# A change to a kernel

A Trainium2 kernel in Tile. Each change is traced through the code before it is run; then its result is given, and at the end why.

## The inputs

From the reference program:

~~~python
D_MODEL = 1024
BATCH = 1
SEQ = 256
DEPTH = 2
HEAD_DIM = 64
RET_HEADS = 4
FOX_HEADS = 4
RWKV_HEADS = 4
RET_W = RET_HEADS * HEAD_DIM
FOX_W = FOX_HEADS * HEAD_DIM
RWKV_W = RWKV_HEADS * HEAD_DIM
RET_CHUNK = 128
FOX_BLOCK = 128
ROPE_BASE = 10000.0
DECAY_LORA = 64
AAA_LORA = 64
GATE_LORA = 128
N_BRANCH = 3
D_FF = -(-(8 * D_MODEL) // (3 * 256)) * 256
NORM_EPS = 1e-6
RET_GN_EPS = 1e-5
RWKV_GN_EPS = 64e-5
RET_COLS = 4 * RET_W
FOX_COLS = 3 * FOX_W + FOX_HEADS
RWKV_COLS = 3 * RWKV_W + DECAY_LORA + AAA_LORA + GATE_LORA
GATE_COLS = N_BRANCH * D_MODEL
IN_COLS = RET_COLS + FOX_COLS + RWKV_COLS + GATE_COLS
GRID_W = 64
NQ_A = 4
NKV_A = 2
NQ_B = 4
NKV_B = 2
NH_C = 4
NQ_D = 4
NKV_D = 2
DIFF_DIM = HEAD_DIM // 2
BRANCH_W = 4 * HEAD_DIM
D_MIX = 4 * BRANCH_W
D_IN = (2 * NQ_A + 2 * NKV_A) * HEAD_DIM + (2 * NQ_B + 2 * NKV_B) * HEAD_DIM + 4 * NH_C * HEAD_DIM + (2 * NQ_D + 2 * NKV_D) * 2 * DIFF_DIM
Q_BLOCK = 128
WINDOW = 128
NA_KH = 8
NA_KW = 16
EPS = 1e-6
def setup_inputs(seed=0):
    out = dict(first_inputs(seed))
    for name, value in second_inputs(seed + 1).items():
        if name != "x":
            out[name + "_2"] = value
    return out
def setup_inputs(seed=0):
    import zlib
    import numpy as np
    out = dict(_drawn_inputs(seed))
    spreads = {}
    factors = {'ret_gn': 5.982,
     'fox_q_norm': 8.0,
     'fox_k_norm': 8.0,
     'rwkv_k_k': 8.0,
     'rwkv_k_a': 5.208,
     'rwkv_gn': 5.814,
     'norm_g_2': 6.055,
     'qn_a_2': 8.0,
     'kn_a_2': 8.0,
     'sink_b_2': 8.0,
     'rpb_c_2': 8.0,
     'lam_k1_2': 2.983,
     'lam_q2_2': 6.989,
     'lam_k2_2': 8.0,
     'subln_d_2': 8.0,
     'final_g_2': 2.783}
    for name, (base, spread) in spreads.items():
        noise = np.random.default_rng([zlib.crc32(name.encode()), seed]).standard_normal(out[name].shape)
        drawn = base * np.exp(spread * noise) if base else spread * noise
        out[name] = __import__('jax').numpy.asarray(drawn.astype(out[name].dtype))
    for name, factor in factors.items():
        out[name] = (out[name] * factor).astype(out[name].dtype)
    return out
~~~

## The kernel

This version passes the check below. Parts that the changes do not touch are left out, as marked.

~~~python
import heapq
import math
from collections import defaultdict
from contextlib import ExitStack
import numpy as np
import concourse.bass as bass
import concourse.tile as tile
from concourse import mybir
F32 = mybir.dt.float32
F32R = mybir.dt.float32r
I32 = mybir.dt.int32
AF = mybir.ActivationFunctionType
ALU = mybir.AluOpType
AX = mybir.AxisListType
PSUM = bass.MemoryType.PSUM
P = 128
S = 256
D = 1024
KT = D // P
L = 2
HD = 64
D_FF = 2816
NFF = D_FF // P
CH = 1024
CHMAX = CH
SPLIT = 2
RW_BUFS = {"r1": 5, "sh": 2, "krs": 2, "s1": 1, "s2": 1, "s3": 2, "s5": 5, "cp": 2, "df": 1, "sel": 1, "xe": 1, "pd": 2, "st": 3}
T2_BUFS = {"t1k": 2, "t2k": 3, "t4k": 3, "s384": 3, "v": 2, "sg": 1}
NEG = -1e30
REUSE = "tile"
BRANCHES = "DAB"
NORM_EPS = 1e-6
E_HALF = math.exp(-0.5)
RET0, FOX0, RWK0, GAT0 = 0, 1024, 1796, 2820
RW_PERM = np.concatenate([
# ... lines 36 to 38 left out
GQ = np.concatenate([np.arange(h * HD, (h + 1) * HD) for h in (0, 2, 1, 3)])
def _constants():
    p = np.arange(P)
    c = {}
    c["ident"] = np.eye(P)
    c["ones"] = np.ones((P, P))
    c["bones"] = (p[:, None] // 64 == p[None, :] // 64).astype(np.float64)
    c["bones2"] = (p[:, None] // 64 == np.arange(2)[None, :]).astype(np.float64)
# ... lines 47 to 54 left out
    c["id64"] = s[:, None] == t[None, :]
    lg = np.log1p(-np.exp2(-5.0 - np.arange(4)))
    i = np.arange(S)
    dq = np.exp(lg[None, :] * i[:, None])
    dk = np.exp(-lg[None, :] * i[:, None]) * 0.125
    dec = np.concatenate([dq, dk], axis=1)
    c["decay"] = np.concatenate([dec[:P], dec[P:]], axis=1)
    low = np.where(p[None, :] >= p[:, None], 0.0, NEG)
    c["mask3"] = np.concatenate([low, np.zeros((P, P)), low.T], axis=1)
    def tab(pos, inv):
        ang = (pos.astype(np.float32)[:, None] * inv.astype(np.float32)[None, :]).astype(np.float32)
        return np.cos(ang.astype(np.float64)), np.sin(ang.astype(np.float64))
    def full(parts):
        cs = np.concatenate([np.concatenate([a, a], axis=1) for a, _ in parts], axis=1)
        sn = np.concatenate([np.concatenate([-b, b], axis=1) for _, b in parts], axis=1)
        return [np.concatenate([z[:P], z[P:]], axis=1) for z in (cs, sn)]
    def inv(d):
        return np.power(np.float32(10000.0), -(np.arange(0, d, 2).astype(np.float32) / np.float32(d)))
# ... lines 73 to 77 left out
def _slices(widths):
    out, o = {}, 0
    for n, w in widths:
        out[n] = (o, w)
        o += w
    return out, o
C_W = [("ident", 128), ("ones", 128),
# ... lines 85 to 88 left out
C_SL, C_N = _slices(C_W)
C_CUT = {"main": (0, C_SL["bones"][0]), "one": (C_SL["bones"][0], C_SL["cosax"][0]), "two": (C_SL["mask3"][0], C_N)}
# ... lines 91 to 93 left out
LORA_N = 512
P2_W = [("normg", 8), ("qn", 64), ("kn", 64), ("sink", 4), ("lam", 128), ("subln", 64)]
P2_SL, P2_N = _slices(P2_W)
def stream1_sizes():
    e = [CH] * 8
    e += [CH] * 8
    e += [CH] * 4 + [520] * 4
    e += [CH] * (8 + 2) + [CH, CH, CH // 2] * 8 + [CH] * (8 + 44)
    e += [CH, 896, 896] * 8
    return e
def stream2_sizes(last):
    e = [CH] * (12 + 8 + 4 + 2)
    return e + ([CH] * 8 if last else [768] * 8 + [CH] * 2)
MARGIN = 1.75
URGENCY = 0.6
SWITCH = 95
BULK = ("mm", "sr_")
ENGINES = ("PE", "Activation", "DVE", "Pool", "SP")
LATENCY = {
# ... lines 113 to 118 left out
def _width(ap):
    return math.prod(c for _, c in ap.ap[1:])
# ... lines 121 to 140 left out
def _kind(entry):
    i = entry[0]
    return i.ins[1].dtype, i.ins[1].ap[0][1], i.is_transpose, _width(i.outs[0]) > 128
# ... lines 144 to 193 left out
    def early(q, head):
        return q in code[head[0]][4] if isinstance(q, str) else q < head[0] or q in head[2]
# ... lines 196 to 222 left out
def arrange(tc):
    code, first, pool = _traced(tc)
    follow = _runs(code)
    after, onstart, blocked = defaultdict(list), defaultdict(list), defaultdict(list)
# ... lines 227 to 245 left out
    def offer(k):
        for g in opens[k]:
            if len(free[g]) < opens[k].count(g):
                blocked[g].append(k)
                return
            ready[k] = max(ready[k], sorted(free[g])[opens[k].count(g) - 1])
        heapq.heappush(future[code[k][1]], (ready[k], k))
    def release(q, t):
        ready[q] = max(ready[q], t)
        wait[q] -= 1
        if not wait[q]:
            offer(q)
# ... lines 258 to 295 left out
    for e in ENGINES:
        for a, b in zip(order[e], order[e][1:]):
            tc.add_manual_dep(code[b][0], code[a][0].name, mybir.DependencyInfo(
                mybir.DependencyClass.NoSync, mybir.DependencyReason.DATA), reason="order")
def build(tc, A, out):
    nc = tc.nc
    ctx = ExitStack()
    with ctx:
        _body(tc, nc, ctx, A, out)
    arrange(tc)
def _body(tc, nc, ctx, A, out):
    V, ACT, G, PE = nc.vector, nc.scalar, nc.gpsimd, nc.tensor
    MUL, ADD, SUB, MAX = ALU.mult, ALU.add, ALU.subtract, ALU.max
    main = ctx.enter_context(tc.tile_pool(name="main", bufs=1))
    wraw = ctx.enter_context(tc.tile_pool(name="wraw", bufs=3))
    wsp = ctx.enter_context(tc.tile_pool(name="wsp", bufs=3))
    small = ctx.enter_context(tc.tile_pool(name="small", bufs=4))
    psm = ctx.enter_context(tc.tile_pool(name="psm", bufs=3, space=PSUM))
    pss = ctx.enter_context(tc.tile_pool(name="pss", bufs=3, space=PSUM))
    psr = ctx.enter_context(tc.tile_pool(name="psr", bufs=2, space=PSUM))
    p1t = main.tile([P, P1_N], F32, name="p1t", tag="par", bufs=2)
    nc.scalar.dma_start(out=p1t, in_=A["p1"][0])
    xT = main.tile([P, KT, S], F32, name="xT")
    cst = {}
    def load_const(n):
        a, b = C_CUT[n]
        t = main.tile([P, b - a], F32, name=f"cst_{n}", tag="cst_main" if n == "main" else "cst")
        nc.sync.dma_start(out=t, in_=A["cst"][:, a:b])
        cst.pop("one", None)
        cst[n] = (t, a, b)
    def C(n):
        o, w = C_SL[n]
        for t, a, b in cst.values():
            if a <= o < b:
                return t[:, o - a:o - a + w]
    def copy(eng, o, i):
        if eng is ACT:
            ACT.copy(out=o, in_=i)
        else:
            eng.tensor_copy(o, i)
    cursor = {"i": 0, "off": 0, "src": None, "sizes": None}
    ahead = []
    def open_stream(src, sizes):
        cursor.update(i=0, off=0, src=src, sizes=sizes)
    def chunk():
        return ahead.pop(0) if ahead else load_chunk()
    def load_chunk(parts=1, between=None):
        e = cursor["sizes"][cursor["i"]]
        o = cursor["off"]
        cursor["i"] += 1
        cursor["off"] += P * e
        raw = wraw.tile([P, CHMAX], F32, name="raw", tag="raw")
        hi = wsp.tile([P, CHMAX], F32R, name="whi", tag="whi", bufs=3)
        lo = wsp.tile([P, CHMAX], F32R, name="wlo", tag="wlo")
        src = cursor["src"][o:o + P * e].rearrange("(p e) -> p e", p=P)
        for i in range(parts):
            sl = slice(i * e // parts, (i + 1) * e // parts)
            nc.sync.dma_start(out=raw[:, sl], in_=src[:, sl])
            n = SPLIT // parts
            for j in range(n):
                sj = slice(sl.start + j * (sl.stop - sl.start) // n, sl.start + (j + 1) * (sl.stop - sl.start) // n)
                ACT.copy(out=hi[:, sj], in_=raw[:, sj])
                V.tensor_sub(lo[:, sj], raw[:, sj], hi[:, sj].bitcast(F32))
            if between is not None and i == 0:
                between()
        return hi[:, :e], lo[:, :e]
    def mm3(ps, a, b, first, last):
        (ah, al), (bh, bl) = a, b
        PE.matmul(ps, lhsT=ah, rhs=bh, start=first, stop=False)
        PE.matmul(ps, lhsT=ah, rhs=bl, start=False, stop=False)
        PE.matmul(ps, lhsT=al, rhs=bh, start=False, stop=last)
    def wide(out, lhsT, rhs, first, last):
        for m in range(2):
            ms = slice(m * 64, (m + 1) * 64)
            PE.matmul(out[ms], lhsT=lhsT[:, ms], rhs=rhs, start=first, stop=last)
    def fm_tile(ps, xop):
        fm_tiles([ps], xop, KT)
    def fm_tiles(pst, xop, cut):
        chs = [[z.rearrange("p (k m) -> p k m", k=KT) for z in chunk()] for _ in pst]
        for ks in (range(cut), range(cut, KT)):
            for ps, ch in zip(pst, chs):
                for k in ks:
                    mm3(ps, (ch[0][:, k], ch[1][:, k]), (xop[0][:, k], xop[1][:, k]), k == 0, k == KT - 1)
    def tm_block(pst, xop, n, kper):
        for c0 in range(0, KT, kper):
            ch = [z.rearrange("p (k m) -> p k m", k=kper) for z in chunk()]
            for kk in range(kper):
                k = c0 + kk
                for tt in range(2):
                    tsl = slice(tt * P, (tt + 1) * P)
                    mm3(pst[tt][:, :n], (xop[0][:, k, tsl], xop[1][:, k, tsl]), (ch[0][:, kk], ch[1][:, kk]),
                        k == 0, k == KT - 1)
    def mmt(name="mm"):
        return psm.tile([P, 512], F32, name=name, tag="mm")
    def smt(name="sm"):
        return pss.tile([P, 512], F32, name=name, tag="sm")
    class Tags:
        def __init__(self, pool, bufs):
            self.pool, self.bufs = pool, bufs
        def tile(self, shape, dt, name, tag):
            return self.pool.tile(shape, dt, name=name, tag=tag, bufs=self.bufs[tag])
    def srt(name="sr"):
        return psr.tile([P, 512], F32, name=name, tag="sr")
    def sm(shape, name, dt=F32):
        return small.tile([P] + list(shape), dt, name=name, tag=f"s_{name}_{int(np.prod(shape))}", bufs=2)
    def rsqrt(src, n, name, scale=1.0, eps=None, floor=None):
        ms = sm([n], name + "ms")
        if floor is not None:
            V.tensor_scalar(ms, src, floor, None, op0=MAX)
        else:
            V.tensor_scalar(ms, src, scale, eps, op0=MUL, op1=ADD)
        iv = sm([n], name + "iv", I32)
        V.tensor_scalar(iv, ms.bitcast(I32), 1, None, op0=ALU.logical_shift_right)
        y = sm([n], name + "y0", I32)
        V.tensor_scalar(y, iv, -1.0, float(0x5F3759DF), op0=MUL, op1=ADD)
        yf = y.bitcast(F32)
        h = sm([n], name + "h")
        V.tensor_scalar(h, ms, -0.5, None, op0=MUL)
        for it in range(3):
            a = sm([n], f"{name}a{it}")
            V.tensor_mul(a, yf, yf)
            b = sm([n], f"{name}b{it}")
            V.tensor_mul(b, a, h)
            y2 = sm([n], f"{name}y{it + 1}")
            V.scalar_tensor_tensor(out=y2, in0=b, scalar=1.5, in1=yf, op0=ADD, op1=MUL)
            yf = y2
        return yf
    def new_op(name):
        hi = main.tile([P, KT, S], F32R, name=name + "h", tag="oph")
        lo = main.tile([P, KT, S], F32R, name=name + "l", tag="opl")
        acc = main.tile([P, S], F32, name=name + "acc", tag="acc")
        return hi, lo, acc
    def square(k, acc):
        x = xT[:, k, :]
        if k == 0:
            ACT.activation(out=acc, in_=x, func=AF.Square)
        else:
            sq = small.tile([P, S], F32, name="sq", tag="sq", bufs=2)
            ACT.activation(out=sq, in_=x, func=AF.Square)
            (V if k >= KT - 2 else G).tensor_add(acc, acc, sq)
    def prep(k, gcol, op, sq=True):
        hi, lo, acc = op
        x = xT[:, k, :]
        ACT.activation(out=hi[:, k, :], in_=x, func=AF.Copy, scale=gcol)
        V.scalar_tensor_tensor(out=lo[:, k, :], in0=x, scalar=gcol, in1=hi[:, k, :].bitcast(F32), op0=MUL, op1=SUB)
        if sq and k > 0:
            square(k - 1, acc)
        if sq and k == KT - 1:
            square(k, acc)
    def residual(m, n, ps, gain, op, scale=0.5):
        xs = xT[:, m:m + n, :].rearrange("p a b -> p (a b)")
        V.scalar_tensor_tensor(out=xs, in0=ps, scalar=scale, in1=xs, op0=MUL, op1=ADD)
        for k in range(m, m + n):
            prep(k, gain(k), op)
    def halves(apart):
        if apart:
            return [srt()[:, 0:S] for _ in range(2)]
        ps = mmt()
        return [ps[:, j * S:(j + 1) * S] for j in range(2)] + [ps]
    def evacuate(m2, pst, gain, op):
        if len(pst) == 3:
            residual(2 * m2, 2, pst[2], gain, op)
        else:
            for j in range(2):
                residual(2 * m2 + j, 1, pst[j], gain, op)
    def rstd(op):
        acc = op[2]
        ps = smt("psr")
        for tt in range(2):
            PE.matmul(ps[:, tt:tt + 1], lhsT=acc[:, tt * P:(tt + 1) * P], rhs=ones[:, 0:1], start=True, stop=True)
        rc = rsqrt(ps[:, 0:2], 2, "rc", 1.0 / D, NORM_EPS)
        rcol = main.tile([P, 2], F32, name="rcol", tag="rcol", bufs=2)
        V.tensor_copy(rcol, rc)
        return rcol
    def rstd_rows(rcol):
        dg = small.tile([P, 2, P], F32, name="dg", tag="sq", bufs=2)
        for tt in range(2):
            V.tensor_scalar(dg[:, tt, :], ident, rcol[:, tt:tt + 1], None, op0=MUL)
        return dg
    def rstd_bc(dg):
        ps2 = smt("psb")
        PE.matmul(ps2[:, :S], lhsT=ones, rhs=dg.rearrange("p a b -> p (a b)"), start=True, stop=True)
        rbc = main.tile([P, S], F32, name="rbc", tag="rbc", bufs=1)
        ACT.copy(out=rbc, in_=ps2[:, :S])
        return rbc
    def bcast(ap, axis, shape):
        return ap.unsqueeze(axis).to_broadcast(shape)
    def rope(pool, qk, nh, cosn, sinn, nseg, tag):
        hd = HD // nseg // 2
        cs = C(cosn).rearrange("p (t d) -> p t d", t=2)
        sn = C(sinn).rearrange("p (t n u d) -> p t n u d", t=2, n=nseg, u=2)
        a = pool.tile([P, 2, nh, HD], F32, name="ropa", tag=tag)
        b = pool.tile([P, 2, nh, HD], F32, name="ropb", tag=tag)
        V.tensor_tensor(a, qk, bcast(cs, 2, [P, 2, nh, HD]), op=MUL)
# ... lines 490 to 496 left out
    def head_sumsq(pool, src, nh, tag):
        sq = pool.tile([P, 2, nh, HD], F32, name="hsq", tag=tag)
        ACT.activation(out=sq, in_=src, func=AF.Square)
        ss = sm([2 * nh], "hss")
        V.reduce_sum(out=ss.rearrange("p (t h) -> p t h", t=2), in_=sq, axis=AX.X)
        return ss
    def silu2(pool, ps, rcol, hrcol, tag, dst, tt):
        gs = pool.tile([P, S], F32, name="gs", tag=tag)
        th = pool.tile([P, S], F32, name="gth", tag=tag)
        ACT.activation(out=gs, in_=ps, func=AF.Copy, scale=rcol[:, tt:tt + 1])
        ACT.activation(out=th, in_=ps, func=AF.Tanh, scale=hrcol[:, tt:tt + 1])
        V.scalar_tensor_tensor(out=dst, in0=th, scalar=1.0, in1=gs, op0=ADD, op1=MUL)
    def to_fm(src):
        ps = smt("pfm")
        v = ps.rearrange("p (f t) -> p f t", f=2)
        for tt in range(2):
            for f in range(2):
                PE.transpose(v[:, f, tt * P:(tt + 1) * P], src[:, tt, f * P:(f + 1) * P], ident)
        return v
# ... lines 516 to 518 left out
        def tmp(name):
            return alloc(name).rearrange("p (g d) -> p g d", d=HD)
        s1 = sm([n], "s1")
        V.reduce_sum(out=s1, in_=y3, axis=AX.X)
# ... lines 523 to 525 left out
        V.tensor_tensor(yc, y3, bcast(mu, 2, shp), op=SUB)
        ACT.activation(out=sq, in_=yc, func=AF.Square)
        s2 = sm([n], "s2")
        V.reduce_sum(out=s2, in_=sq, axis=AX.X)
        r = rsqrt(s2, n, "ln", 1.0 / HD, eps)
        V.tensor_tensor(yn, yc, bcast(r, 2, shp), op=MUL)
        return yn
    def layer1(l, op, pp, nxt):
        def PR(n):
            o, w = P1_SL[n]
            return pp[:, o:o + w]
# ... lines 537 to 540 left out
        with lctx:
            mx = lctx.enter_context(tc.tile_pool(name=f"mx{l}", bufs=1))
            tctx = ExitStack()
            rw = Tags(lctx.enter_context(tc.tile_pool(name=f"rw{l}", bufs=2)), RW_BUFS)
            t2 = Tags(tctx.enter_context(tc.tile_pool(name=f"t2{l}", bufs=2)), T2_BUFS)
            def new_y(n):
                return [mx.tile([P, 2, S], F32R, name=f"y{n}{z}") for z in "hl"]
            gt = mx.tile([P, KT, S], F32, name="gt")
            yw, y0, y1 = new_y("w"), new_y("r"), new_y("f")
            steps = rwkv_part(l, PR, op, rw, yw)
            rcol, hrcol, rbc = next(steps)
            def rwkv(n=1):
                for _ in range(n):
                    next(steps, None)
            ret, fox = ret_part(PR, hop, rcol, hrcol, t2, y0), fox_part(PR, hop, rcol, t2, y1)
            for part in (ret, ret, ret, fox, fox, fox):
                next(part, None)
                rwkv()
            tctx.close()
            mc = lctx.enter_context(tc.tile_pool(name=f"mc{l}", bufs=1, reuse_waits=REUSE))
            mop = [mc.tile([P, KT, S], F32R, name=f"mop{z}") for z in "hl"]
            def gate(m2, gz):
                ps = mmt()
                for j in range(2):
                    fm_tile(ps[:, j * S:(j + 1) * S], hop)
                V.tensor_tensor(gz, ps.rearrange("p (j t) -> p j t", j=2), bcast(rbc, 1, [P, 2, S]), op=MUL)
                ACT.activation(out=gz, in_=gz, func=AF.Tanh, scale=0.5)
            def branch(ch, y):
                ps = mmt()
                for j in range(2):
                    for k in range(2):
                        mm3(ps[:, j * S:(j + 1) * S], (ch[0][:, j, k], ch[1][:, j, k]),
                            (y[0][:, k], y[1][:, k]), k == 0, k == 1)
                return ps
            def flat(t):
                return t.rearrange("p a b -> p (a b)")
# ... lines 577 to 579 left out
            for c in range(2):
                ch = [z.rearrange("p (m k n) -> p m k n", m=4, k=2) for z in chunk()]
                for m2 in range(2):
                    ps = branch([z[:, 2 * m2:2 * m2 + 2] for z in ch], y0)
                    gm = flat(gt[:, 4 * c + 2 * m2:4 * c + 2 * m2 + 2, :])
                    V.scalar_tensor_tensor(out=gm, in0=gm, scalar=1.0, in1=ps, op0=ADD, op1=MUL)
            for b, y in ((1, y1), (2, yw)):
                if b == 2:
                    rwkv(100)
                for m2 in range(4):
                    if b == 1:
                        rwkv()
                    gz = mc.tile([P, 2, S], F32, name="gz", tag="gz", bufs=2)
                    gate(m2, gz)
                    ps = branch([z.rearrange("p (m k n) -> p m k n", m=2, k=2) for z in chunk()], y)
                    ms = slice(2 * m2, 2 * m2 + 2)
                    gm, dm = flat(gz), flat(gt[:, ms, :])
                    V.scalar_tensor_tensor(out=gm, in0=gm, scalar=1.0, in1=ps, op0=ADD, op1=MUL)
                    if b == 1:
                        G.tensor_add(dm, dm, gm)
                        continue
                    mh, ml = flat(mop[0][:, ms, :]), flat(mop[1][:, ms, :])
                    V.tensor_add(dm, dm, gm)
                    ACT.copy(out=mh, in_=dm)
# ... lines 604 to 615 left out
        with tc.tile_pool(name=f"ff{l}", bufs=1) as ff, tc.tile_pool(name=f"ft{l}", bufs=3) as ft:
            ah = ff.tile([P, NFF, S], F32R, name="ah")
            al = ff.tile([P, NFF, S], F32R, name="al")
            rbc2 = None
            def act(i, pst):
                gu = ft.tile([P, 2, S], F32, name="gu")
# ... lines 622 to 626 left out
                th = ft.tile([P, S], F32, name="fth")
                ACT.activation(out=th, in_=gu[:, 0], func=AF.Tanh, scale=0.5)
                sg = ft.tile([P, S], F32, name="fsg")
                V.scalar_tensor_tensor(out=sg, in0=th, scalar=1.0, in1=gu[:, 0], op0=ADD, op1=MUL)
                af = ft.tile([P, S], F32, name="faf")
                G.tensor_mul(af, sg, gu[:, 1])
# ... lines 633 to 662 left out
    def ret_part(PR, hop, rcol, hrcol, t2, yop):
        ps = [mmt(), mmt()]
        tm_block(ps, hop, 512, 2)
        qk = t2.tile([P, 2, 8, HD], F32, name="rqk", tag="t4k")
        for tt in range(2):
            ACT.activation(out=qk[:, tt].rearrange("p h d -> p (h d)"), in_=ps[tt], func=AF.Copy, scale=rcol[:, tt:tt + 1])
        yield
        ps = [mmt(), mmt()]
        tm_block(ps, hop, 512, 2)
        v = t2.tile([P, 2, S], F32, name="rv", tag="v")
        sg = t2.tile([P, 2, S], F32, name="rsg", tag="sg")
        for tt in range(2):
            ACT.activation(out=v[:, tt], in_=ps[tt][:, 0:S], func=AF.Copy, scale=rcol[:, tt:tt + 1])
            silu2(t2, ps[tt][:, S:], rcol, hrcol, "t1k", sg[:, tt], tt)
        yield
        rot = rope(t2, qk, 8, "cos64", "sin64", 1, "t4k")
        G.tensor_tensor(rot, rot, bcast(C("decay").rearrange("p (t h) -> p t h", t=2), 3, [P, 2, 8, HD]), op=MUL)
        qT = t2.tile([P, 2, 2, S], F32, name="rqT", tag="t4k")
# ... lines 681 to 684 left out
        for h in range(4):
# ... lines 686 to 689 left out
            sT = t2.tile([P, 384], F32, name="rsT", tag="s384")
# ... lines 691 to 697 left out
        yn = layernorm(lambda n: t2.tile([P, 512], F32, name=n, tag="t2k"), po, 8, 1e-5)
        y = t2.tile([P, 2, S], F32, name="ry", tag="t2k")
# ... lines 700 to 703 left out
        for f in range(2):
            ACT.activation(out=yop[0][:, f], in_=pt[:, f], func=AF.Copy, scale=hg[:, f:f + 1])
            V.scalar_tensor_tensor(out=yop[1][:, f], in0=pt[:, f], scalar=hg[:, f:f + 1],
                                   in1=yop[0][:, f].bitcast(F32), op0=MUL, op1=SUB)
    def fox_part(PR, hop, rcol, t2, yop):
        ps = [mmt(), mmt()]
        tm_block(ps, hop, 512, 2)
        qk = t2.tile([P, 2, 8, HD], F32, name="fqk", tag="t4k")
        for tt in range(2):
            ACT.activation(out=qk[:, tt].rearrange("p h d -> p (h d)"), in_=ps[tt], func=AF.Copy, scale=rcol[:, tt:tt + 1])
        yield
        ps = [mmt(), mmt()]
        tm_block(ps, hop, 260, 2)
        v = t2.tile([P, 2, S], F32, name="fv", tag="v")
        f = sm([2, 4], "ff")
        for tt in range(2):
            ACT.activation(out=v[:, tt], in_=ps[tt][:, 0:S], func=AF.Copy, scale=rcol[:, tt:tt + 1])
            V.scalar_tensor_tensor(out=f[:, tt], in0=ps[tt][:, S:260], scalar=rcol[:, tt:tt + 1], in1=PR("fb"),
                                   op0=MUL, op1=ADD)
        nf = sm([2, 4], "nf")
        V.tensor_scalar(nf, f, -1.0, None, op0=MUL)
        af = sm([2, 4], "af")
        V.tensor_tensor(af, f, nf, op=MAX)
        ef = sm([2, 4], "ef")
        ACT.activation(out=ef, in_=af, func=AF.Exp, scale=-1.0)
        lf = sm([2, 4], "lf")
        ACT.activation(out=lf, in_=ef, func=AF.Ln, bias=1.0)
        mf = sm([2, 4], "mf")
        V.tensor_scalar(mf, f, 0.0, None, op0=ALU.min)
# ... lines 733 to 737 left out
        PE.matmul(pc[:, 4:8], lhsT=C("tri"), rhs=lgf[:, 1], start=True, stop=False)
        PE.matmul(pc[:, 4:8], lhsT=ones, rhs=lgf[:, 0], start=False, stop=True)
        ss = head_sumsq(t2, qk, 8, "t4k")
        r = rsqrt(ss, 16, "fr", 1.0 / HD, NORM_EPS)
        aug = t2.tile([P, 2, 8, 66], F32, name="aug", tag="t4k")
# ... lines 743 to 749 left out
        V.scalar_tensor_tensor(out=gc[0:66], in0=PR("gq")[0:66], scalar=0.125, in1=PR("gk")[0:66], op0=MUL, op1=MUL)
        qT = t2.tile([P, 2, 2, S], F32, name="fqT", tag="t4k")
        kT = t2.tile([P, 2, 2, S], F32, name="fkT", tag="t4k")
        for z, dst in ((0, qT), (1, kT)):
            for h2 in range(2):
# ... lines 755 to 759 left out
                if z:
                    ACT.activation(out=dd, in_=pt[0:66], func=AF.Copy, scale=gc[0:66])
                else:
                    V.tensor_copy(dd, pt[0:66])
# ... lines 764 to 767 left out
        def scores(h):
            sc = smt("fsc")
            pe = pes[h] = t2.tile([P, 384], F32, name="fpe", tag="s384")
# ... lines 771 to 775 left out
            for tt in range(2):
                V.tensor_tensor_reduce(out=pe[:, sl[tt]], in0=sc[:, sl[tt]], in1=fm[:, 256 - tt * P:], scale=1.0, scalar=-3e38,
                                       op0=ADD, op1=MAX, accum_out=mxv[:, tt:tt + 1])
            nm = sm([2], "fnm")
            V.tensor_scalar(nm, mxv, -1.0, None, op0=MUL)
            for tt in range(2):
                ACT.activation(out=pe[:, sl[tt]], in_=pe[:, sl[tt]], func=AF.Exp, bias=nm[:, tt:tt + 1],
                               accum_out=sums[:, tt, h:h + 1])
        def flip(h):
            pp = smt("fpp")
            for j in range(3):
                PE.transpose(pp[:, j * P:(j + 1) * P], pes[h][:, j * P:(j + 1) * P], ident)
            pTs[h] = t2.tile([P, 3, P], F32, name="fpT", tag="s384")
            copy(ACT if h % 2 else V, pTs[h].rearrange("p a b -> p (a b)"), pp[:, 0:384])
        def weigh(h):
            pT = pTs[h]
            vh = slice(h * HD, (h + 1) * HD)
            wide(po[:, h * HD:(h + 1) * HD], pT[:, 0], v[:, 0, vh], True, True)
            wide(po[:, S + h * HD:S + (h + 1) * HD], pT[:, 1], v[:, 0, vh], True, False)
            wide(po[:, S + h * HD:S + (h + 1) * HD], pT[:, 2], v[:, 1, vh], False, True)
# ... lines 796 to 804 left out
        y = t2.tile([P, 2, S], F32, name="fy", tag="t2k")
# ... lines 806 to 810 left out
    def rwkv_part(l, PR, op, rw, yop):
        hop = (op[0], op[1])
        def r1t(name, w=512):
            return rw.tile([P, 520], F32, name=name, tag="r1")[:, :w]
        def s3t(name):
            return rw.tile([P, 1536], F32, name=name, tag="s3")
        def s5t(name):
            return rw.tile([P, 1024], F32, name=name, tag="s5")
        def s1t(name):
            return rw.tile([P, 2176], F32, name=name, tag="s1")
        lora = s5t("lora")[:, :LORA_N]
        nc.sync.dma_start(out=lora, in_=A["lora"][l])
        wa2, g2 = lora[:, 0:256], lora[:, 256:512]
        par = sm([8], "par")
        V.tensor_scalar(par[:, 0:2], PR("w0"), 0.5, None, op0=MUL)
        V.tensor_scalar(par[:, 2:4], PR("a0"), 0.5, None, op0=MUL)
        V.tensor_scalar(par[:, 4:6], PR("ka"), 0.5, None, op0=MUL)
        V.tensor_scalar(par[:, 6:8], PR("ka"), -0.5, 1.0, op0=MUL, op1=ADD)
        hs = [slice(0, 64), slice(64, 128)]
        rm = C("rmask")
        def c8(t):
            return t.rearrange("p (g t) -> p g t", g=8)
        def zs(z):
            return slice(z * S, (z + 1) * S)
        sh = [rw.tile([P, S], F32, name="sh", tag="sh") for _ in range(2)]
        kS, rS = [rw.tile([P, 512], F32, name=n, tag="krs") for n in ("kS", "rS")]
        arv = s1t("arv")[:, :2048].rearrange("p (g s d) -> p g s d", g=8, s=4)
        pst = []
        rbc = None
        def shift(m):
            cp = rw.tile([P, S + 1], F32, name="cp", tag="cp")
            G.memset(cp[:, 0:1], 0.0)
            V.tensor_mul(cp[:, 1:S + 1], pst[m], rbc)
            df = rw.tile([P, S], F32, name="df", tag="df")
            G.tensor_sub(df, cp[:, 0:S], cp[:, 1:S + 1])
            mc = PR("mu")[:, m:m + 1]
            z, r = divmod(m - 2, 3)
            if m > 1 and r == 2:
                dst = arv[:, 4 * z:4 * z + 4, 1, :]
                V.scalar_tensor_tensor(out=dst, in0=df.rearrange("p (c t) -> p c t", c=4), scalar=mc,
                                       in1=cp[:, 1:S + 1].rearrange("p (c t) -> p c t", c=4), op0=MUL, op1=ADD)
                return
            dst = sh[m] if m < 2 else (kS, rS)[r][:, zs(z)]
            V.scalar_tensor_tensor(out=dst, in0=df, scalar=mc, in1=cp[:, 1:S + 1], op0=MUL, op1=ADD)
            if m == 0:
                ACT.activation(out=dst[0:64], in_=dst[0:64], func=AF.Tanh)
            elif m == 1:
                ACT.activation(out=dst, in_=dst, func=AF.Tanh, scale=0.5)
                V.tensor_scalar(dst, dst, 0.5, 0.5, op0=MUL, op1=ADD)
        pst += [srt()[:, 0:S] for _ in range(2)]
        fm_tiles(pst, hop, 6)
        rcol = rstd(op)
        dg = rstd_rows(rcol)
        hrcol = main.tile([P, 2], F32, name="hrcol", tag="hrcol", bufs=2)
        V.tensor_scalar(hrcol, rcol, 0.5, None, op0=MUL)
        for m in range(2, 8):
            if m % 2 == 0:
                ps = mmt()
            pst.append(ps[:, (m % 2) * S:(m % 2 + 1) * S])
            fm_tile(pst[m], hop)
            if m == 3:
                rbc = rstd_bc(dg)
                shift(0), shift(1)
            if m % 2:
                shift(m - 1), shift(m)
        yield rcol, hrcol, rbc
        th, sg = sh
        pw, pa, pg = srt("pw"), srt("pa"), srt("pg")
        for z in range(2):
            cs = slice(z * P, (z + 1) * P)
            PE.matmul(pw[:, zs(z)], lhsT=wa2[0:64, cs], rhs=th[0:64], start=True, stop=True)
        for z in range(2):
            cs = slice(z * P, (z + 1) * P)
            PE.matmul(pa[:, zs(z)], lhsT=wa2[64:128, cs], rhs=th[64:128], start=True, stop=True)
        for z in range(2):
            cs = slice(z * P, (z + 1) * P)
            PE.matmul(pg[:, zs(z)], lhsT=g2[:, cs], rhs=sg, start=True, stop=True)
        lw, ta, gF = r1t("lw"), r1t("ta"), r1t("gF")
        for z in range(2):
            ACT.activation(out=lw[:, zs(z)], in_=pw[:, zs(z)], func=AF.Tanh, scale=0.5, bias=par[:, z:z + 1])
        for z in range(2):
            ACT.activation(out=ta[:, zs(z)], in_=pa[:, zs(z)], func=AF.Tanh, scale=0.5, bias=par[:, 2 + z:3 + z])
        ACT.copy(out=gF, in_=pg)
        V.tensor_scalar(lw, lw, -0.5 * E_HALF, -0.5 * E_HALF, op0=MUL, op1=ADD)
        ACT.activation(out=lw, in_=lw, func=AF.Exp)
        yield
        Pe = c8(r1t("Pe", 520))
        G.memset(Pe[:, :, 0:1], 1.0)
        for g in range(8):
            V.tensor_tensor_scan(Pe[:, g, 1:65], lw[:, g * 64:(g + 1) * 64], ones[:, 0:64], 1.0, op0=MUL, op1=MUL)
        Pi, kkr, sq, k2 = [s5t(n)[:, :512] for n in ("Pi", "kkr", "kksq", "k2")]
        V.reciprocal(c8(Pi), Pe[:, :, 1:65])
        for z in range(2):
            V.tensor_scalar(kkr[:, zs(z)], kS[:, zs(z)], PR("kk")[:, z:z + 1], None, op0=MUL)
        ACT.activation(out=sq, in_=kkr, func=AF.Square)
        pq = srt("pq")
        for g in range(4):
            PE.matmul(pq[:, 2 * g:2 * g + 2], lhsT=sq[:, g * P:(g + 1) * P], rhs=C("bones2"), start=True, stop=True)
        rk8 = rsqrt(pq[:, 0:8], 8, "kk", floor=1e-24)
        rb = sq
        V.tensor_copy(c8(rb), bcast(rk8, 2, [P, 8, HD]))
        pb = srt("pkb")
        for g in range(4):
            PE.transpose(pb[:, g * P:(g + 1) * P], rb[:, g * P:(g + 1) * P], ident)
        yield
        kkn = kkr
        V.tensor_mul(kkn, kkr, pb)
        for z in range(2):
            V.tensor_scalar(k2[:, zs(z)], ta[:, zs(z)], par[:, 4 + z:5 + z], par[:, 6 + z:7 + z], op0=MUL, op1=ADD)
        V.tensor_mul(k2, k2, kS)
        bv = ta
        V.tensor_scalar(bv, ta, 0.5, 0.5, op0=MUL, op1=ADD)
        V.tensor_mul(bv, kkn, bv)
        rk = r1t("rkb")
        for z in range(2):
            V.scalar_tensor_tensor(out=rk[:, zs(z)], in0=rS[:, zs(z)], scalar=PR("rk")[:, z:z + 1], in1=k2[:, zs(z)], op0=MUL, op1=MUL)
        pn = srt("pbon")
        PE.matmul(pn, lhsT=C("bones"), rhs=rk, start=True, stop=True)
        bon = rk
        V.tensor_tensor(c8(bon), c8(pn), arv[:, :, 1, :], op=MUL)
        bk = s3t("bk").rearrange("p (g s d) -> p g s d", g=8, s=3)
        bh = s3t("bh").rearrange("p (g s d) -> p g s d", g=8, s=3)
        V.scalar_tensor_tensor(out=arv[:, :, 0, :], in0=c8(kkn), scalar=-1.0, in1=Pe[:, :, 0:64], op0=MUL, op1=MUL)
        ACT.copy(out=arv[:, :, 2, :], in_=arv[:, :, 0, :])
        V.tensor_mul(arv[:, :, 3, :], c8(rS), Pe[:, :, 1:65])
        V.tensor_tensor(bk[:, :, 0, :], c8(bv), c8(Pi), op=MUL)
        V.tensor_mul(bk[:, :, 1, :], c8(k2), c8(Pi))
        ACT.copy(out=bk[:, :, 2, :], in_=bk[:, :, 0, :])
        pcb = Pe[:, :, 64:65]
        pc8 = pcb.to_broadcast([P, 8, HD])
        for s in range(2):
            (G if s else V).tensor_tensor(bh[:, :, s, :], bk[:, :, s, :], pc8, op=MUL)
        ACT.copy(out=bh[:, :, 2, :], in_=bh[:, :, 0, :])
        rt, dpc = c8(r1t("rt")), c8(r1t("dpc"))
        ACT.copy(out=rt, in_=arv[:, :, 3, :])
        G.tensor_tensor(dpc, bcast(C("id64"), 1, [P, 8, HD]), pc8, op=MUL)
        yield
        gm = rw.tile([P, 2048], F32, name="gm", tag="s2").rearrange("p (z e c t) -> p z e c t", z=2, e=2, c=4)
        def GM(g, e):
            return gm[:, g // 4, e, g % 4]
        def pair(t, g, e):
            return t[hs[e], g, e:e + 2, :].rearrange("p s d -> p (s d)")
        for z in range(2):
            for e in range(2):
                pG = srt("pG")
                for c in range(4):
                    g = 4 * z + c
                    PE.matmul(pG[:, c * P:(c + 1) * P], lhsT=pair(bk, g, e), rhs=arv[hs[e], g, 2:4, :].rearrange("p s d -> p (s d)"),
                              start=True, stop=True)
                V.tensor_tensor(gm[:, z, e], pG.rearrange("p (c t) -> p c t", c=4), bcast(rm, 1, [P, 4, P]), op=MUL)
        yield
        X = s5t("X").rearrange("p (g t) -> p g t", g=8)
        uv, tbk = [s5t(n).rearrange("p (z e c t) -> p z e c t", z=2, e=2, c=4) for n in ("uv", "tbk")]
        ept = s5t("ept").rearrange("p (g t) -> p g t", g=8)
        G.memset(ept, 0.0)
        for z in range(2):
# ... lines 967 to 977 left out
        def UV(t, g, e):
            return t[:, g // 4, e, g % 4]
        yield
        dd = c8(r1t("dd"))
        sh4 = [64, 2, 4, 64]
        for e in range(2):
# ... lines 984 to 987 left out
        sel = rw.tile([P, 8, 16], F32, name="sel", tag="sel")
        V.reduce_sum(out=sel, in_=dd.rearrange("p g (i t) -> p g t i", i=4), axis=AX.X)
        ae = s1t("ae").rearrange("p (g t u) -> p g t u", g=8, u=17)
        xe = rw.tile([P, 8, 17], F32, name="xe", tag="xe")
# ... lines 992 to 996 left out
        for t in range(1, 16):
            pd = rw.tile([P, 8, 17], F32, name="pd", tag="pd")
# ... lines 999 to 1002 left out
        for g in range(8):
            for e in range(2):
                PE.matmul(px[hs[e], g * 64:(g + 1) * 64], lhsT=GM(g, e)[hs[1 - e], 0:64], rhs=UV(uv, g, e)[hs[1 - e]],
                          start=True, stop=True)
        V.tensor_copy(X[:, :, 64:128], c8(px))
        dT = s3t("dT")[:, :1024].rearrange("p (g t) -> p g t", g=8)
        V.tensor_tensor(dT.rearrange("p g (i t) -> p g i t", i=8), xe[:, :, 1:17].unsqueeze(2).to_broadcast([P, 8, 8, 16]),
# ... lines 1010 to 1012 left out
        def halves(lhs, rhs, name, use, transpose=False):
            for z in range(2):
                ps = srt(name)
                for c in range(4):
                    g = 4 * z + c
                    if transpose:
                        PE.transpose(ps[:, c * P:(c + 1) * P], lhs[:, g, :], ident)
                    else:
                        PE.matmul(ps[:, c * P:(c + 1) * P], lhsT=lhs[:, g, :], rhs=rhs[:, g, :], start=True, stop=True)
                use(z, ps.rearrange("p (c t) -> p c t", c=4))
        def zg(t, z):
            return t[:, 4 * z:4 * z + 4]
# ... lines 1025 to 1027 left out
        Y = X
        for it in range(3):
            Yn = s5t("Y").rearrange("p (g t) -> p g t", g=8)
            halves(mT, Y, "pY", lambda z, ps: V.tensor_add(zg(Yn, z), ps, zg(X, z)))
            Y = Yn
        yield
        W = c8(s3t("W")[:, :512])
        def take_u(z, ps):
            ACT.copy(out=zg(W, z), in_=ps[:, :, 0:64])
            for e in range(2):
                V.tensor_copy(uv[hs[e], z, e], ps[hs[e], :, 64:128])
        halves(dT, Y, "pU", take_u)
        yield
        QT, MS = c8(s3t("QT")[:, :512]), c8(s1t("MS")[:, :512])
# ... lines 1042 to 1053 left out
        for c in range(3):
            for z in range(2):
                for e in range(2):
                    PE.matmul(pS[hs[e], (2 * c + z) * 64:(2 * c + z + 1) * 64], lhsT=UV(tbk, 4 * z + c, e), rhs=UV(uv, 4 * z + c, e),
                              start=True, stop=True)
        su = r1t("su", 384)
        V.tensor_copy(su, pS[:, 0:384])
        pY = [srt("pYo"), smt("pYo")]
        def yo(e, z, c):
            return pY[e][hs[c % 2], (2 * z + c // 2) * HD:(2 * z + c // 2 + 1) * HD]
# ... lines 1064 to 1069 left out
        for c in range(1, 3):
# ... lines 1071 to 1075 left out
            sn = rw.tile([P, P], F32, name="st", tag="st")
            V.tensor_add(sn, ns, su[:, c * P:(c + 1) * P])
            st.append(sn)
        yr = r1t("yr")
        yrv = yr.rearrange("p (z t e d) -> p z t e d", z=2, t=2, e=2)
        for z in range(2):
# ... lines 1082 to 1087 left out
        yield
        yn = layernorm(r1t, yr, 8, 64e-5)
        pt = srt("pyT")
        for g in range(4):
            PE.transpose(pt[:, g * P:(g + 1) * P], yn[:, 2 * g:2 * g + 2, :].rearrange("p e d -> p (e d)"), ident)
        y = r1t("wy")
        for z in range(2):
            V.scalar_tensor_tensor(out=y[:, zs(z)], in0=pt[:, zs(z)], scalar=PR("rgn")[:, z:z + 1], in1=bon[:, zs(z)], op0=MUL, op1=ADD)
        V.tensor_mul(y, y, gF)
        yh, yl = [t.rearrange("p a b -> p (a b)") for t in yop]
        ACT.copy(out=yh, in_=y)
        V.tensor_sub(yl, y, yh.bitcast(F32))
    def layer2(l, op, pp, nxt, last):
        def PR(n):
            o, w = P2_SL[n]
            return pp[:, o:o + w]
        open_stream(A[f"w2_{l}"], stream2_sizes(last))
        hop = (op[0], op[1])
        hrcol = main.tile([P, 2], F32, name="hrcol", tag="hrcol", bufs=2)
# ... lines 1107 to 1109 left out
        with lctx:
            mp = lctx.enter_context(tc.tile_pool(name=f"mp{l}", bufs=1))
            b3 = lctx.enter_context(tc.tile_pool(name=f"b3{l}", bufs=1))
            b2 = lctx.enter_context(tc.tile_pool(name=f"b2{l}", bufs=4))
            rpb = mp.tile([P, 4, 2, S], F32, name="rpb")
            nc.sync.dma_start(out=rpb, in_=A["rpb"][l])
            mixh = mp.tile([P, KT, S], F32R, name="mixh")
            mixl = mp.tile([P, KT, S], F32R, name="mixl")
            def b3t(name, w):
                if w == 768:
                    return b3.tile([P, 768], F32, name=name, tag="rope", bufs=5)
                return b3.tile([P, 512], F32, name=name, tag="head", bufs=10)
            def b2t(name):
                return b2.tile([P, 512], F32, name=name, tag="b2")
# ... lines 1124 to 1128 left out
            le = sm([2], "lame")
            ACT.activation(out=le, in_=ls, func=AF.Exp)
            nlam = main.tile([P, 1], F32, name="nlam", tag="nlam", bufs=2)
            V.tensor_sub(nlam, le[:, 1:2], le[:, 0:1])
            V.tensor_scalar(nlam, nlam, -lam_init, None, op0=ADD)
            def qkv(kind):
                nonlocal rcol
# ... lines 1136 to 1142 left out
                qk = mp.tile([P, 1024], F32, name="qk", tag="qk", bufs=2)[:, 0:2 * nh * HD].rearrange("p (t h d) -> p t h d", t=2, h=nh)
                v = mp.tile([P, 512], F32, name="v", tag="v", bufs=3).rearrange("p (t w) -> p t w", t=2)
                for tt in range(2):
                    rc = rcol[:, tt:tt + 1]
                    ACT.activation(out=qk[:, tt].rearrange("p h d -> p (h d)"), in_=ps[tt][:, 0:nh * HD], func=AF.Copy, scale=rc)
                    if nk == 2:
                        ACT.activation(out=v[:, tt, 0:P], in_=ps[tt][:, 384:512], func=AF.Copy, scale=rc)
                return qk, v
            def gates(ps, go, kind):
                sg = mp.tile([P, 2, S], F32, name=f"sg{kind}")
                for tt in range(2):
                    silu2(b2, ps[tt][:, go:go + S], rcol, hrcol, "b2h", sg[:, tt], tt)
                if kind == "D":
                    sgf = sg.rearrange("p t (h d) -> p (t h) d", d=HD)
                    G.tensor_tensor(sgf, sgf, bcast(PR("subln"), 1, [P, 8, HD]), op=MUL)
                return sg
# ... lines 1159 to 1189 left out
            def attend(kind, qk, v):
# ... lines 1191 to 1194 left out
                qT, kT = [[b2.tile([P, 2, S], F32R, name=f"{n}{z}", tag=f"{n}{z}", bufs=2) for z in "hl"] for n in ("qT", "kT")]
                qkf = qk.rearrange("p t h d -> p t (h d)")
                for z, dst in ((0, qT), (1, kT)):
# ... lines 1198 to 1204 left out
                    src, sc = pt[:, 0:nf * S], ksc if z else 1.0
                    ACT.activation(out=dh, in_=src, func=AF.Copy, scale=sc)
                    V.scalar_tensor_tensor(out=dl, in0=src, scalar=sc, in1=dh.bitcast(F32), op0=MUL, op1=SUB)
                sums = sm([2, 4], "sums")
# ... lines 1209 to 1214 left out
                def scores(h):
                    pr, e = h // 2, h % 2
                    kp = pr if kind == "C" else 0
                    pw = pws[h] = b3t("pw", 512).rearrange("p (t j) -> p t j", t=2)
                    if kind == "D":
                        ee = []
                        for c in range(2):
# ... lines 1222 to 1230 left out
                            for tt in range(2):
                                ACT.activation(out=ex[:, tt], in_=sc[:, tt], func=AF.Exp, bias=nm[:, tt:tt + 1],
                                               accum_out=(s0, s1)[c][:, tt, h:h + 1])
                            ee.append(ex)
# ... lines 1235 to 1238 left out
                        for tt in range(2):
                            V.scalar_tensor_tensor(out=pw[:, tt], in0=ee[1][:, tt], scalar=cf[:, tt:tt + 1], in1=ee[0][:, tt],
                                                   op0=MUL, op1=ADD)
                        return
                    rows = slice(e * 64, e * 64 + 64)
# ... lines 1244 to 1251 left out
                    else:
                        src = pw
                        for tt in range(2):
                            init = PR("sink")[:, h:h + 1] if kind == "B" else -3e38
                            msk = bm[tt] if kind == "B" else rpb[:, h, tt]
                            V.tensor_tensor_reduce(out=src[:, tt], in0=sc[:, tt], in1=msk, scale=1.0, scalar=init,
                                                   op0=ADD, op1=MAX, accum_out=mxv[:, tt:tt + 1])
                    V.tensor_scalar(nm, mxv, -1.0, None, op0=MUL)
                    for tt in range(2):
                        ACT.activation(out=pw[:, tt], in_=src[:, tt], func=AF.Exp, bias=nm[:, tt:tt + 1],
                                       accum_out=sums[:, tt, h:h + 1])
                    if kind == "B":
                        es = sm([2], "es")
                        ACT.activation(out=es, in_=nm, func=AF.Exp, bias=PR("sink")[:, h:h + 1])
                        V.tensor_add(sden[:, :, h], sums[:, :, h], es)
                def flip(h):
                    pp2 = smt("pp2").rearrange("p (j i) -> p j i", j=2)
                    for jt in range(2):
                        for tt in range(2):
                            PE.transpose(pp2[:, jt, tt * P:(tt + 1) * P], pws[h][:, tt, jt * P:(jt + 1) * P], ident)
                    pTs[h] = b3t("pT", 512).rearrange("p (j i) -> p j i", j=2)
                    copy(ACT if h % 2 else V, pTs[h], pp2)
                def weigh(h):
                    vc = slice(h * HD, (h + 1) * HD) if kind == "C" else slice((h % 2) * HD, (h % 2 + 1) * HD)
                    for tt in range(2):
                        for jt in range(2):
                            wide(po[:, tt * S + h * HD:tt * S + (h + 1) * HD], pTs[h][:, jt, tt * P:(tt + 1) * P],
                                 v[:, jt, vc], jt == 0, jt == 1)
# ... lines 1280 to 1290 left out
                o1 = mp.tile([P, 512], F32, name=f"o1{kind}")
# ... lines 1292 to 1301 left out
            def finish(kind, mi, o1, sg):
                fs = 0.5 * (1.0 - lam_init) if kind == "D" else 0.5
                V.tensor_mul(o1, o1, sg.rearrange("p t w -> p (t w)"))
                pt = to_fm(o1.rearrange("p (t w) -> p t w", t=2))
                mh, ml = mixh[:, mi:mi + 2], mixl[:, mi:mi + 2]
                ACT.activation(out=mh, in_=pt, func=AF.Copy, scale=fs)
                V.scalar_tensor_tensor(out=ml.rearrange("p a b -> p (a b)"), in0=pt.rearrange("p a b -> p (a b)"), scalar=fs,
                                       in1=mh.rearrange("p a b -> p (a b)").bitcast(F32), op0=MUL, op1=SUB)
# ... lines 1310 to 1312 left out
            def project(kind):
                qs[kind], vs[kind] = qkv(kind)
                qs[kind] = turn(kind, qs[kind])
# ... lines 1316 to 1323 left out
            for tt in range(2):
                ACT.activation(out=v[:, tt], in_=ps[tt][:, 0:S], func=AF.Copy, scale=rcol[:, tt:tt + 1])
            sgC = gates(ps, S, "C")
            ob[k3] = attend(k3, qs[k3], vs[k3])
# ... lines 1328 to 1338 left out
                def add_x(m2, ps):
                    xs = xT[:, 2 * m2:2 * m2 + 2, :].rearrange("p a b -> p (a b)")
                    V.tensor_add(xs, ps, xs)
# ... lines 1342 to 1365 left out
            fx = [mp.tile([P, D], F32, name="fx", tag="qk", bufs=2) for _ in range(2)]
# ... lines 1367 to 1372 left out
            fg = mp.tile([P, D], F32, name="fg")
            nc.sync.dma_start(out=fg, in_=A["fg"])
            chs = [None] * KT
            def piece(n, tt, part):
                k = order[n]
                tsl = slice(tt * P, (tt + 1) * P)
                ps, c0, w = part
                mm3(ps[:, 0:w], (mixh[:, k, tsl], mixl[:, k, tsl]), [z[:, c0:c0 + w] for z in chs[n]], n == 0, n == KT - 1)
# ... lines 1381 to 1386 left out
            warm2 = small.tile([P, 1], F32, name="warm2", tag="warm", bufs=1)
            ACT.activation(out=warm2, in_=chs[KT - 1][0][:, 0:1].bitcast(F32), func=AF.Sqrt, scale=0.0)
            for tt in range(2):
                gx = [b2t("gx"), b2t("gx")]
                mean = None
                for part in parts[tt]:
# ... lines 1393 to 1401 left out
                    if part is not parts[tt][-1]:
                        more = sm([1], "finm")
                        if mean is None:
                            V.tensor_scalar(more, ss, 1.0 / D, NORM_EPS, op0=MUL, op1=ADD)
                        else:
                            V.scalar_tensor_tensor(out=more, in0=ss, scalar=1.0 / D, in1=mean, op0=MUL, op1=ADD)
                        mean = more
                r2 = sm([1], "fins")
                ACT.activation(out=r2, in_=ss, func=AF.Sqrt, scale=1.0 / D, bias=mean)
                r3 = sm([1], "fini")
                V.reciprocal(r3, r2)
                for c in range(2):
                    csl = slice(c * 512, (c + 1) * 512)
                    if c:
                        ACT.activation(out=fx[tt][:, csl], in_=gx[c], func=AF.Copy, scale=r3)
                    else:
                        V.tensor_scalar(fx[tt][:, csl], gx[c], r3, None, op0=MUL)
# ... lines 1419 to 1422 left out
    warm = small.tile([P, 1], F32, name="warm", tag="warm", bufs=1)
    G.memset(warm, 0.0)
    ACT.activation(out=warm, in_=warm, func=AF.Tanh)
    def load_x(k):
        nc.sync.dma_start(out=xT[:, k:k + 2, :], in_=A["xT"][:, k:k + 2, :])
        for j in range(k, k + 2):
            prep(j, p1t[:, mg + j:mg + j + 1], op, False)
# ... lines 1430 to 1437 left out
    load_const("main")
    ident, ones = C("ident"), C("ones")
    load_const("one")
    p1b = main.tile([P, P1_N], F32, name="p1t", tag="par", bufs=2)
    nc.sync.dma_start(out=p1b, in_=A["p1"][1])
    op = layer1(0, op, p1t, lambda k: p1b[:, mg + k:mg + k + 1])
    q1 = main.tile([P, P2_N], F32, name="q1", tag="p2", bufs=2)
    nc.sync.dma_start(out=q1, in_=A["p2"][0])
    q2 = main.tile([P, P2_N], F32, name="q2", tag="p2", bufs=2)
# ... lines 1447 to 1452 left out
def _fm(w):
    k, m = w.shape
    return w.reshape(k // P, P, m // P, P).transpose(2, 1, 0, 3)
def _tm(w, kper):
    k, n = w.shape
    return w.reshape(k // P // kper, kper, P, n).transpose(0, 2, 1, 3)
def _pack(parts):
    return np.concatenate([np.ascontiguousarray(x).reshape(-1) for x in parts])
def _cols(v, n):
    return np.ascontiguousarray(v.reshape(n, P).T)
def _rep(v):
    return np.broadcast_to(v.reshape(1, -1), (P, v.size))
def host_arrays(I):
    g = {k: np.asarray(v) for k, v in I.items()}
    H = {}
# ... lines 1468 to 1471 left out
    for l in range(L):
# ... lines 1473 to 1489 left out
        pc = {
# ... lines 1491 to 1493 left out
            "rgn": _cols(g["rwkv_gn"][l], 2), "fb": _rep(g["fox_f_bias"][l]),
            "gq": np.concatenate([g["fox_q_norm"][l], np.ones(64, np.float32)])[:, None],
            "gk": np.concatenate([g["fox_k_norm"][l], np.full(64, 8.0, np.float32)])[:, None],
        }
# ... lines 1498 to 1538 left out
def kernel(**inputs):
    import concourse.bacc as _bacc
    from concourse.bass_utils import run_bass_kernel_spmd as _run
    H = host_arrays(inputs)
    nc = _bacc.Bacc("TRN2", target_bir_lowering=False, num_devices=1)
    aps = {k: nc.dram_tensor(f"in_{k}", v.shape, F32, kind="ExternalInput").ap() for k, v in H.items()}
    out = nc.dram_tensor("out_0", (S, D), F32, kind="ExternalOutput").ap()
    with tile.TileContext(nc) as tc:
        build(tc, aps, out)
    r = _run(nc, [{f"in_{k}": v for k, v in H.items()}], core_ids=[0])
    return np.asarray(r.results[0]["out_0"]).reshape(1, S, D)
~~~

## The check

Each version is built for the chip and then run in the instruction-level simulator with its race detector on. The run must end, and the outputs must be finite and agree with the reference within bounds. A version can fail by a data race, a semaphore race, a deadlock, NaN or inf, wrong values, a read of memory that it has not written, or a refusal by the build. The simulator fills memory that was never written with NaN and refuses most reads of bytes that still belong to an earlier tile. Tile gives a tile its slot at its first write; tiles of one tag take their slots in the order in which the code first writes them, while other ready work may be reordered; a deadlock over slots is found when the kernel is built.

## Change 1, to the kernel above

~~~diff
--- before.py
+++ after.py
@@ -404,22 +404,15 @@
             V.tensor_scalar(ms, src, floor, None, op0=MAX)
         else:
             V.tensor_scalar(ms, src, scale, eps, op0=MUL, op1=ADD)
-        iv = sm([n], name + "iv", I32)
-        V.tensor_scalar(iv, ms.bitcast(I32), 1, None, op0=ALU.logical_shift_right)
-        y = sm([n], name + "y0", I32)
-        V.tensor_scalar(y, iv, -1.0, float(0x5F3759DF), op0=MUL, op1=ADD)
-        yf = y.bitcast(F32)
-        h = sm([n], name + "h")
-        V.tensor_scalar(h, ms, -0.5, None, op0=MUL)
-        for it in range(3):
-            a = sm([n], f"{name}a{it}")
-            V.tensor_mul(a, yf, yf)
-            b = sm([n], f"{name}b{it}")
-            V.tensor_mul(b, a, h)
-            y2 = sm([n], f"{name}y{it + 1}")
-            V.scalar_tensor_tensor(out=y2, in0=b, scalar=1.5, in1=yf, op0=ADD, op1=MUL)
-            yf = y2
-        return yf
+        yf = sm([n], name + "y0")
+        G.tensor_scalar(yf, ms, -0.5, None, op0=ALU.pow)
+        a = sm([n], name + "a")
+        V.scalar_tensor_tensor(out=a, in0=yf, scalar=-0.5, in1=yf, op0=MUL, op1=MUL)
+        b = sm([n], name + "b")
+        V.tensor_mul(b, a, ms)
+        y2 = sm([n], name + "y1")
+        V.scalar_tensor_tensor(out=y2, in0=b, scalar=1.5, in1=yf, op0=ADD, op1=MUL)
+        return y2
     def new_op(name):
         hi = main.tile([P, KT, S], F32R, name=name + "h", tag="oph")
         lo = main.tile([P, KT, S], F32R, name=name + "l", tag="opl")
~~~

### Trace

1. Inventory of the diff, one hunk inside `rsqrt`.
- Removed: `iv` and `y` (I32 tiles), `h`, and the three-trip loop with `a{it}`, `b{it}`, `y{it+1}`.
- Added: `yf = sm([n], name + "y0")` in F32, written by `G.tensor_scalar(yf, ms, -0.5, None, op0=ALU.pow)`.
- Added: `a`, `b`, `y2` under the names `name + "a"`, `"b"`, `"y1"`, all written by the Vector engine.
- The return value is `y2`, now of tag `s_{name}y1_{n}` instead of `s_{name}y3_{n}`.
- No PSUM tile, DMA or hand-written semaphore is touched.

2. The arithmetic. Does one correction give the same quantity? `a` is (yf * -0.5) * yf = -0.5·yf². `b` is a·ms = -0.5·ms·yf². `y2` is (b + 1.5)·yf, which is yf·(1.5 - 0.5·ms·yf²), the Newton step for ms^(-1/2). The old code had h = -0.5·ms and b = yf²·h, the same product in another grouping. The old seed was the integer trick, off by some percent, and needed three trips. The new seed is the power itself. A relative seed error e leaves about 1.5·e² after the step, so even e = 1e-3 leaves 1.5e-6. The factor and sign agree.

3. Range of the operands. In the affine branch, `ms` is scale·sum + eps with a sum of squares, so it is at least about eps: 1e-6, 1e-5 or 64e-5. The power is at most 1000. In the floor branch, `rsqrt(pq[:, 0:8], 8, "kk", floor=1e-24)` gives ms ≥ 1e-24.
- Extreme trip: yf = 1e12, a = -0.5e24, b = -0.5, y2 = 1.0·1e12. fp32 holds 1e24 well below 3e38, and 1e-24 is above the normal minimum of about 1e-38.
- Large input: ms = 1e4 gives yf = 1e-2, a = -5e-5, b = -0.5, y2 = 1e-2.

No zero or negative base reaches `pow`, so no NaN or inf comes from this line.

4. Memory reach of the new Pool instruction. GpSimd cannot touch PSUM, as the Trainium skill's PSUM page states. Some callers pass PSUM: `rsqrt(ps[:, 0:2], 2, "rc", ...)` and `pq[:, 0:8]`. Does Pool read either? Its input is `ms`, and `ms = sm([n], name + "ms")` comes from the SBUF pool `small`. The PSUM source is still read by `V.tensor_scalar(ms, src, ...)`. Input and output of the Pool line are both SBUF, F32, [128, n], at partition 0.

5. Is the Pool form legal otherwise? The signature matches the existing single-operator calls `V.tensor_scalar(ms, src, floor, None, op0=MAX)`: scalar1 a float, scalar2 None, op0 given. The output is now F32, so there is no integer cast of a float power. The Trainium skill does not say which ALU operators a Pool `tensor_scalar` accepts, and it lists no exclusion of `pow`. This remains a residual question rather than a finding. `scalar_tensor_tensor` with op0=MUL, op1=MUL is already issued on Vector in `fox_part` for `gc`, with an immediate scalar of 0.125, so the form used for `a` has a printed counterpart.

6. Who writes each operand before its first read?
- `ms`: written over all n columns by Vector, then read by Pool and later by `b`.
- `yf`: written by Pool over all n columns, read by `a` twice and by `y2`.
- `a`: written by Vector, read by `b`. `b`: written by Vector, read by `y2`.

For "kk", the eight columns of `pq` come from four matmuls writing `2 * g:2 * g + 2` for g = 0, 1, 2, 3, that is columns 0-1, 2-3, 4-5, 6-7. For "rc", columns 0 and 1 come from tt = 0 and 1. No uninitialised byte enters `ms`.

7. Ordering across engines. The old chain lived wholly on Vector; the new one goes Vector → Pool → Vector. Could Pool read `ms` early, or Vector read `yf` early? Both are pool tiles accessed through ordinary instructions, outside any critical section, so Tile records the read-after-write pairs and generates the semaphores. Inside Pool, the eight cores are not mutually ordered, but this instruction reads only what Vector wrote, and later readers are on Vector behind its completion. The cross-core warning finds no producer-consumer pair here.

8. Slots and tags. Each `sm` tag has bufs=2. Names become, for "rc": rcms, rcy0, rca, rcb, rcy1; the pattern is alike for "fr", "kk" and "ln". Does a new tag meet an existing one? Printed `sm` names include par, ff, nf, af, ef, lf, mf, hss, s1, s2, lame, fnm, es, finm, fins, fini; none equals rca, kka, fra, lna or their b forms. The returned tile formerly had two slots of y3 and now has two of y1. The consumer of `y1` inside the old loop is gone, so the same number of result tiles rotates through as many slots. `rcol` still copies its value out. Seven tags per caller vanish, so space shrinks.

9. Tile reuse between calls. At the third call under one name, `yf` reuses the first call's y0 slot. Pool's write then waits for the first call's `a` and `y2` reads on Vector. Those depend only on call one's own Pool result and `ms`, so this wait points backward in the traced order and closes no cycle.

10. The custom ordering. `arrange` simulates all of `ENGINES`, which includes "Pool", and adds NoSync edges between neighbours on an engine. Pool already carries `G.tensor_add`, `G.tensor_tensor` and `G.memset`. Could the new Pool item sit behind one that needs its result? An order produced by placing only ready instructions is a valid linear order of dependencies. The bodies of `_cost`, `_traced`, `_runs` and `_ranks`, and part of `arrange`, are left out, so the handling of a Pool `tensor_scalar` there cannot be checked.

11. Neighbours on the shared SBUF port. A Vector op in a two-port mode, or with two SBUF inputs, can block Pool or be blocked. The Trainium skill's SBUF page describes an exclusive lock held for one instruction, which costs time and leaves the bytes alone. The two-input Vector ops `a`, `b`, `y2` all start at partition 0, so the different-quadrant hang condition does not arise from them.

12. Weighing. Arithmetic, ranges, initialisation, slots and engine reach all close. The riskiest new access is Pool's read of `ms` and write of `yf`; it is closed by `ms = sm([n], name + "ms")` being SBUF and by Tile's generated waits. What remains is whether the build accepts `pow` on Pool, against which no printed line speaks. The forecast is a pass, with a build refusal as the main alternative.

Verdict before the run: it passes the check (chance of passing: 82 in 100).

### Result

The version was refused by the build.

~~~text
AssertionError: tensor_scalar on nc.gpsimd: op0=pow and op1=bypass must each be one of bypass, add, subtract, mult, max, min, is_equal, is_gt, is_ge, is_le, is_lt, the Pool engine's TENSOR_SCALAR op set (neuron-cc: NCC_IXCG966 "Instruction engine check failed (Pool)"; a bit-vector op pair is a Vector-engine-only form there, NCC_IBIR766). not_equal and the bit-vector ops run on nc.vector.tensor_scalar; divide, pow, mod and abs_max on neither engine's tensor_scalar
  line 544, in layer1: rcol, hrcol, rbc = next(steps)
  line 855, in rwkv_part: rcol = rstd(op)
  line 459, in rstd: rc = rsqrt(ps[:, 0:2], 2, "rc", 1.0 / D, NORM_EPS)
  line 408, in rsqrt: G.tensor_scalar(yf, ms, -0.5, None, op0=ALU.pow)
~~~

## Trying a fix

The build refuses `G.tensor_scalar(yf, ms, -0.5, None, op0=ALU.pow)`. The message prints the pair op0=pow, op1=bypass: bypass is in the Pool operator set, pow is not. The first call traced is `rstd(op)` in `rwkv_part`, reached from `layer1`, but every caller of `rsqrt` would meet the same line. Change 1 brought it in with its new seed. The message also excludes pow from the Vector engine's `tensor_scalar`, so changing the engine alone cannot mend it. A repair that leaves the single correction has to supply ms^(-1/2) in F32 by instructions that exist. The last stage of `layer2` prints such a pair: an `AF.Sqrt` activation into `r2`, then `V.reciprocal(r3, r2)`. No other printed line uses `ALU.pow`. Mending inside `rsqrt` covers all callers.

~~~diff
--- before.py
+++ after.py
@@ -406,5 +406,7 @@
             V.tensor_scalar(ms, src, scale, eps, op0=MUL, op1=ADD)
         yf = sm([n], name + "y0")
-        G.tensor_scalar(yf, ms, -0.5, None, op0=ALU.pow)
+        sd = sm([n], name + "sd")
+        ACT.activation(out=sd, in_=ms, func=AF.Sqrt)
+        V.reciprocal(yf, sd)
         a = sm([n], name + "a")
         V.scalar_tensor_tensor(out=a, in0=yf, scalar=-0.5, in1=yf, op0=MUL, op1=MUL)
~~~

Both replacement forms already build in `layer2`. The floor 1e-24 gives sd = 1e-12 and yf = 1e12, both normal in fp32, and the one correction shrinks the table's error quadratically. The new tag has two small slots per caller, still fewer tags than the original chain. New risks are the added Scalar-engine dependency under `arrange`, whose body is partly left out, and more switches between activation tables. All tiles are tracked, so a pass is likely. Chance of passing: 88 in 100.

The patched version passed the check.

The run confirms that the refusal is gone and that a Scalar-engine square root, a Vector reciprocal and the single correction stay within the check's bounds; the patched version was not run on a chip. The patch cures the fault for the check. It gives up computing the seed on Pool in one instruction, and adds one small tag per caller name. No other printed place needs mending.

## Why change 1 failed

The operator set of the issuing engine decides the case: an ALU operator that exists elsewhere is still refused in a `tensor_scalar` whose engine does not take it. The rule comes from the build's own assertion, which fires while the kernel is being traced, so tile sizes, values and ordering play no part. Before the change, `rsqrt` kept its seed on Vector, with `ALU.logical_shift_right` and then `op0=MUL, op1=ADD`, and asked for no power.

On a chip. The build refuses this version, so no program exists and nothing reaches a chip.

The trace in hindsight. Step 5 went wrong. It asked whether "the Pool form" is legal, compared the call's shape with `V.tensor_scalar(ms, src, floor, None, op0=MAX)`, and left the operator as "a residual question rather than a finding". That precedent shares the argument pattern but differs in both engine and operator. Step 12 then rested the pass on "against which no printed line speaks", which is the absence of a rule.

The printed code shows no list of accepted operators, so it could not prove the refusal. It did give a warning: before the change no printed line used `ALU.pow` on any engine, and no printed `G` call was a `tensor_scalar`. The printed final stage of `layer2` takes its inverse root by `AF.Sqrt` and `V.reciprocal`, the route that the patched version follows.

Step 8 also miscounts. The old chain used thirteen small tags per caller name (ms, iv, y0, h, a0 to a2, b0 to b2 and y1 to y3), and the new one uses five: ms, y0, a, b, y1. Thirteen less five is eight tags fewer, where the step says seven.

To carry over. When a change brings in an ALU operator or moves an instruction to another engine, check that exact pair of engine and operator against the instruction's accepted set; a printed call with the same argument shape but another engine or another operator does not establish it.
